# Attention scheduling in the two-layer hybrid encoder: placement of scores, normalisation and transposes, and release of the probability tiles

A Trainium2 kernel in Tile, reviewed for correctness before it was run.

## The reference

~~~python
import math
import jax, jax.numpy as jnp
from jax import lax
import numpy as np
D_MODEL = 2048
BATCH = 1
SEQ = 256
DEPTH = 2
ATT_HEAD_DIM = 64
ATT_SLOTS = 8
DILATION_PAIRS = ((128, 1), (512, 4), (2048, 16))
N_DIL = len(DILATION_PAIRS)
ATT_HEADS = ATT_SLOTS * N_DIL
ATT_WIDTH = ATT_HEADS * ATT_HEAD_DIM
ATT_OUT = ATT_SLOTS * ATT_HEAD_DIM
SSD_HEAD_DIM = 64
SSD_INNER = D_MODEL // 2
SSD_HEADS = SSD_INNER // SSD_HEAD_DIM
SSD_GROUPS = 2
SSD_HPG = SSD_HEADS // SSD_GROUPS
SSD_STATE = 128
SSD_CONV = 5
SSD_CHUNK = 128
CONV_CH = SSD_INNER + 2 * SSD_GROUPS * SSD_STATE
POOL_WINDOWS = (2, 4, 8, 16)
POOL_GROUP = D_MODEL // 16
POOL_WIDTH = POOL_GROUP * len(POOL_WINDOWS)
MIX_WIDTH = ATT_OUT + SSD_INNER + POOL_WIDTH
IN_SIZES = (ATT_WIDTH, ATT_WIDTH, ATT_WIDTH, SSD_INNER, CONV_CH, 2 * SSD_HEADS, POOL_WIDTH)
IN_WIDTH = sum(IN_SIZES)
D_FF = -(-8 * D_MODEL // (3 * 256)) * 256
RMS_EPS = 1e-6
NEG_INF = -1e30
kernel_name = "hybrid_dilated_ssd_pool_encoder"
def rms_norm(x, w):
    xf = x.astype(jnp.float32)
    y = xf * lax.rsqrt(jnp.mean(xf * xf, axis=-1, keepdims=True) + RMS_EPS)
    return (y * w.astype(jnp.float32)).astype(x.dtype)
def alibi_slopes():
    k = jnp.arange(1, ATT_HEADS + 1, dtype=jnp.float32)
    return (2.0 ** (-8.0 * k / ATT_HEADS)).reshape(N_DIL, ATT_SLOTS)
def dilated_window_attention(q, k, v, slopes, window, dilation):
    b, s, h, e = q.shape
    half = window // (2 * dilation)
    L = s // dilation
    nb = -(-L // half)
    Lp = nb * half
    def split(t):
        t = t.reshape(b, L, dilation, h, e).transpose(0, 2, 3, 1, 4)
        return jnp.pad(t, ((0, 0), (0, 0), (0, 0), (0, Lp - L), (0, 0)))
    def band(t):
        tp = jnp.pad(t, ((0, 0), (0, 0), (0, 0), (half, half), (0, 0))).reshape(b, dilation, h, nb + 2, half, e)
        return jnp.concatenate([tp[:, :, :, :-2], tp[:, :, :, 1:-1], tp[:, :, :, 2:]], axis=-2)
    qb = split(q).reshape(b, dilation, h, nb, half, e)
    kb = band(split(k))
    vb = band(split(v))
    scores = jnp.einsum('bdhiqe,bdhike->bdhiqk', qb, kb) * (e ** -0.5)
    qpos = jnp.arange(nb)[:, None] * half + jnp.arange(half)[None, :]
    kpos = jnp.arange(nb)[:, None] * half - half + jnp.arange(3 * half)[None, :]
    rel = kpos[:, None, :] - qpos[:, :, None]
    valid = (jnp.abs(rel) <= half) & (kpos[:, None, :] >= 0) & (kpos[:, None, :] < L)
    dist = (jnp.abs(rel) * dilation).astype(jnp.float32)
    scores = scores - slopes[:, None, None, None] * dist[None]
    scores = jnp.where(valid, scores, NEG_INF)
    m = jnp.max(scores, axis=-1, keepdims=True)
    p = jnp.exp(scores - m)
    l = jnp.sum(p, axis=-1, keepdims=True)
    o = jnp.einsum('bdhiqk,bdhike->bdhiqe', p, vb) / l
    lse = m[..., 0] + jnp.log(l[..., 0])
    o = o.reshape(b, dilation, h, Lp, e)[:, :, :, :L].transpose(0, 3, 1, 2, 4).reshape(b, s, h, e)
    lse = lse.reshape(b, dilation, h, Lp)[:, :, :, :L].transpose(0, 3, 1, 2).reshape(b, s, h)
    return o, lse
def ssd_scan(x, dt, a, bm, cm):
    bsz, s, g, h, p = x.shape
    n = bm.shape[-1]
    q = SSD_CHUNK
    c = s // q
    x = x.reshape(bsz, c, q, g, h, p)
    dt = dt.reshape(bsz, c, q, g, h)
    bm = bm.reshape(bsz, c, q, g, n)
    cm = cm.reshape(bsz, c, q, g, n)
    a_cs = jnp.cumsum((dt * a).transpose(0, 3, 4, 1, 2), axis=-1)
    lower = jnp.tril(jnp.ones((q, q), dtype=bool))
    diff = a_cs[..., :, None] - a_cs[..., None, :]
    seg = jnp.where(lower, jnp.exp(jnp.minimum(diff, 0.0)), 0.0)
    xdt = x * dt[..., None]
    cb = jnp.einsum('bclgn,bcsgn->bgcls', cm, bm)
    y_diag = jnp.einsum('bgcls,bghcls,bcsghp->bclghp', cb, seg, xdt)
    decay_states = jnp.exp(a_cs[..., -1:] - a_cs)
    states = jnp.einsum('bclgn,bghcl,bclghp->cbghpn', bm, decay_states, xdt)
    chunk_decay = jnp.exp(a_cs[..., -1]).transpose(3, 0, 1, 2)
    def step(carry, inp):
        st, dec = inp
        return carry * dec[..., None, None] + st, carry
    init = jnp.zeros((bsz, g, h, p, n), dtype=x.dtype)
    _, prev = lax.scan(step, init, (states, chunk_decay))
    y_off = jnp.einsum('bclgn,cbghpn,bghcl->bclghp', cm, prev, jnp.exp(a_cs))
    return (y_diag + y_off).reshape(bsz, s, g, h, p)
def ssd_mixer(z, xbc_raw, dt_raw, conv_w, conv_b, dt_bias, a_log, d_skip, norm_w):
    b, s, _ = z.shape
    pad = SSD_CONV // 2
    xbc = lax.conv_general_dilated(xbc_raw, conv_w.astype(jnp.float32)[:, None, :], window_strides=(1,),
                                   padding=[(pad, pad)], dimension_numbers=('NWC', 'WIO', 'NWC'),
                                   feature_group_count=CONV_CH)
    xbc = jax.nn.silu(xbc + conv_b.astype(jnp.float32))
    xs = xbc[..., :SSD_INNER].reshape(b, s, SSD_GROUPS, SSD_HPG, SSD_HEAD_DIM)
    gn = SSD_GROUPS * SSD_STATE
    bm = xbc[..., SSD_INNER:SSD_INNER + gn].reshape(b, s, SSD_GROUPS, SSD_STATE)
    cm = xbc[..., SSD_INNER + gn:].reshape(b, s, SSD_GROUPS, SSD_STATE)
    a = -jnp.exp(a_log.astype(jnp.float32)).reshape(2, SSD_GROUPS, SSD_HPG)
    dt = jax.nn.softplus(dt_raw.reshape(b, s, 2, SSD_GROUPS, SSD_HPG)
                         + dt_bias.astype(jnp.float32).reshape(2, SSD_GROUPS, SSD_HPG))
    flip = lambda t: t[:, ::-1]
    y_fwd = ssd_scan(xs, dt[:, :, 0], a[0], bm, cm)
    y_bwd = flip(ssd_scan(flip(xs), flip(dt[:, :, 1]), a[1], flip(bm), flip(cm)))
    y = y_fwd + y_bwd + xs * d_skip.astype(jnp.float32).reshape(SSD_GROUPS, SSD_HPG)[..., None]
    y = y.reshape(b, s, SSD_INNER) * jax.nn.silu(z)
    yg = y.reshape(b, s, SSD_GROUPS, SSD_INNER // SSD_GROUPS)
    yg = yg * lax.rsqrt(jnp.mean(yg * yg, axis=-1, keepdims=True) + RMS_EPS)
    return yg.reshape(b, s, SSD_INNER) * norm_w.astype(jnp.float32)
def multiscale_pool(u, pool_w, pool_scale):
    b, s, _ = u.shape
    cs = jnp.concatenate([jnp.zeros((b, 1, POOL_WIDTH), u.dtype), jnp.cumsum(u, axis=1)], axis=1)
    t = jnp.arange(s)
    outs = []
    for g, w in enumerate(POOL_WINDOWS):
        sl = slice(g * POOL_GROUP, (g + 1) * POOL_GROUP)
        lo = jnp.clip(t - w // 2, 0, s)
        hi = jnp.clip(t + w // 2, 0, s)
        cnt = (hi - lo).astype(jnp.float32)
        mean = (cs[:, hi, sl] - cs[:, lo, sl]) / cnt[None, :, None]
        outs.append(jnp.einsum('bsc,cd->bsd', mean - u[..., sl], pool_w[g].astype(jnp.float32)))
    return jnp.concatenate(outs, axis=-1) * pool_scale.astype(jnp.float32)
def hybrid_layer(x, norm1_w, w_in, conv_w, conv_b, dt_bias, a_log, d_skip, ssd_norm_w,
                 pool_w, pool_scale, w_out, norm2_w, w_gate, w_up, w_down):
    b, s, _ = x.shape
    h = rms_norm(x, norm1_w)
    proj = jnp.matmul(h, w_in).astype(jnp.float32)
    cuts = [int(c) for c in np.cumsum(IN_SIZES)[:-1]]
    q, k, v, z, xbc, dt_raw, u = jnp.split(proj, cuts, axis=-1)
    q = q.reshape(b, s, N_DIL, ATT_SLOTS, ATT_HEAD_DIM)
    k = k.reshape(b, s, N_DIL, ATT_SLOTS, ATT_HEAD_DIM)
    v = v.reshape(b, s, N_DIL, ATT_SLOTS, ATT_HEAD_DIM)
    slopes = alibi_slopes()
    outs, lses = [], []
    for gi, (window, dilation) in enumerate(DILATION_PAIRS):
        o, l = dilated_window_attention(q[:, :, gi], k[:, :, gi], v[:, :, gi], slopes[gi], window, dilation)
        outs.append(o)
        lses.append(l)
    wts = jax.nn.softmax(jnp.stack(lses, axis=-1), axis=-1)
    att = jnp.sum(jnp.stack(outs, axis=-1) * wts[:, :, :, None, :], axis=-1).reshape(b, s, ATT_OUT)
    ssd = ssd_mixer(z, xbc, dt_raw, conv_w, conv_b, dt_bias, a_log, d_skip, ssd_norm_w)
    pool = multiscale_pool(u, pool_w, pool_scale)
    mix = jnp.concatenate([att, ssd, pool], axis=-1).astype(x.dtype)
    x = x + jnp.matmul(mix, w_out)
    h = rms_norm(x, norm2_w)
    ff = jax.nn.silu(jnp.matmul(h, w_gate)) * jnp.matmul(h, w_up)
    return x + jnp.matmul(ff, w_down)
def setup_inputs(seed: int = 0) -> dict:
    key = jax.random.key(seed)
    ks = jax.random.split(key, 20)
    f32 = jnp.float32
    nrm = lambda k, shape, scale: jax.random.normal(k, shape, f32) * scale
    dt0 = jnp.exp(jax.random.uniform(ks[6], (DEPTH, 2, SSD_HEADS), f32) * (math.log(0.1) - math.log(0.001))
                  + math.log(0.001))
    return {
        "x": nrm(ks[0], (BATCH, SEQ, D_MODEL), 1.0),
        "norm1_w": 1.0 + nrm(ks[1], (DEPTH, D_MODEL), 0.02),
        "w_in": nrm(ks[2], (DEPTH, D_MODEL, IN_WIDTH), D_MODEL ** -0.5),
        "conv_w": nrm(ks[3], (DEPTH, SSD_CONV, CONV_CH), SSD_CONV ** -0.5),
        "conv_b": nrm(ks[4], (DEPTH, CONV_CH), 0.02),
        "dt_bias": dt0 + jnp.log(-jnp.expm1(-dt0)),
        "a_log": jnp.log(jax.random.uniform(ks[7], (DEPTH, 2, SSD_HEADS), f32, 1.0, 16.0)),
        "d_skip": 1.0 + nrm(ks[8], (DEPTH, SSD_HEADS), 0.02),
        "ssd_norm_w": 1.0 + nrm(ks[9], (DEPTH, SSD_INNER), 0.02),
        "pool_w": nrm(ks[10], (DEPTH, len(POOL_WINDOWS), POOL_GROUP, POOL_GROUP), POOL_GROUP ** -0.5),
        "pool_scale": 1.0 + nrm(ks[11], (DEPTH, POOL_WIDTH), 0.02),
        "w_out": nrm(ks[12], (DEPTH, MIX_WIDTH, D_MODEL), MIX_WIDTH ** -0.5),
        "norm2_w": 1.0 + nrm(ks[13], (DEPTH, D_MODEL), 0.02),
        "w_gate": nrm(ks[14], (DEPTH, D_MODEL, D_FF), D_MODEL ** -0.5),
        "w_up": nrm(ks[15], (DEPTH, D_MODEL, D_FF), D_MODEL ** -0.5),
        "w_down": nrm(ks[16], (DEPTH, D_FF, D_MODEL), D_FF ** -0.5),
        "final_norm_w": 1.0 + nrm(ks[17], (D_MODEL,), 0.02),
    }
def reference(x, norm1_w, w_in, conv_w, conv_b, dt_bias, a_log, d_skip, ssd_norm_w, pool_w, pool_scale,
              w_out, norm2_w, w_gate, w_up, w_down, final_norm_w):
    for l in range(DEPTH):
        x = hybrid_layer(x, norm1_w[l], w_in[l], conv_w[l], conv_b[l], dt_bias[l], a_log[l], d_skip[l],
                         ssd_norm_w[l], pool_w[l], pool_scale[l], w_out[l], norm2_w[l],
                         w_gate[l], w_up[l], w_down[l])
    return rms_norm(x, final_norm_w)
_drawn_inputs = setup_inputs
def setup_inputs(seed=0):
    import zlib
    import numpy as np
    out = dict(_drawn_inputs(seed))
    spreads = {}
    factors = {'d_skip': 6.145,
     'ssd_norm_w': 3.456,
     'pool_scale': 5.417,
     'norm2_w': 3.356,
     'final_norm_w': 2.826}
    for name, (base, spread) in spreads.items():
        noise = np.random.default_rng([zlib.crc32(name.encode()), seed]).standard_normal(out[name].shape)
        drawn = base * np.exp(spread * noise) if base else spread * noise
        out[name] = __import__('jax').numpy.asarray(drawn.astype(out[name].dtype))
    for name, factor in factors.items():
        out[name] = (out[name] * factor).astype(out[name].dtype)
    return out
~~~

## The kernel before

This version deadlocked:

~~~text
DeadlockException: Deadlock detected!
Tile raw_3611 (needed by I-3612, InstDMACopy from kernel.py::104) is waiting for a slot of tag 'raw' (without tag= or offset=, a tile's tag is its name) of pool 'rawp' (bufs=3); all of that tag's slots are held by raw_3396, raw_3480, raw_3551.
Tile pts_3465 (needed by I-3466, InstTensorCopy from kernel.py::587) is waiting for a slot of tag 't2' of pool 's2' (bufs=38); all of that tag's slots are held by mix_2248, mix_2251, mix_2325, mix_2328, mix_2804, mix_2807, mix_2847, mix_2868, mix_2871, mix_3198, plw_2904, pts_3432, rc_2906, rc_2907, s_3450, s_3457, v_1610, v_1612, v_1837, v_1839, v_2063, v_2065, xp_118, xp_121, xp_124, xp_127, xp_149, xp_152, xp_155, xp_158, xp_212, xp_215, xp_218, xp_221, xp_270, xp_273, xp_276, xp_279.
If the tiles on a line above must be live at the same time, raise bufs= for their tag or give some of them another tag.
  line 939, in kernel: with tile.TileContext(nc) as tc, ExitStack() as ctx:
~~~

~~~python
from contextlib import ExitStack
import numpy as np
import concourse.bass as bass
import concourse.tile as tile
from concourse import mybir
F32 = mybir.dt.float32
F32R = mybir.dt.float32r
AF = mybir.ActivationFunctionType
ALU = mybir.AluOpType
L = 2
T = 256
KT = 16
D = 2048
DFF = 5632
PARTS = (4, 4, 3)
ATT = 1536
INNER = 1024
EPS = 1e-6
SLOT_D = [2.0 ** (-(s + 1) / 3.0) for s in range(8)]
GROUP_C = [2.0 ** (-8.0 * g / 3.0) for g in range(3)]
P_N1, P_N2, P_CW, P_CB, P_SN, P_PS, P_DT, P_NUM = 0, 16, 32, 92, 104, 112, 116, 118
C_U, C_ONE, C_LW, C_ID, C_QS, C_NUM = 0, 128, 256, 384, 512, 516
LEAD = 3
RAW_AHEAD = 2
HELD = 2
HEADS_AT = 6
CONV_ORDER = (8, 9, 10, 11, 0, 1, 2, 3, 4, 5, 6, 7)
MIX_ATT = (8, 9, 10, 14)
MIX_POOL = (15, 13, 12, 11)
def trunk(ctx, tc, xT, xin, wall, par, fin, dsk, plw, cst, dtab, rcnt, out):
    nc = tc.nc
    PE, ACT, DVE, POOL = nc.tensor, nc.scalar, nc.vector, nc.gpsimd
    const = ctx.enter_context(tc.tile_pool(name="const", bufs=1))
    xres = ctx.enter_context(tc.tile_pool(name="xres", bufs=2))
    rawp = ctx.enter_context(tc.tile_pool(name="rawp", bufs=3))
    hlp = ctx.enter_context(tc.tile_pool(name="hlp", bufs=LEAD + 2))
    s2 = ctx.enter_context(tc.tile_pool(name="s2", bufs=38))
    s1 = ctx.enter_context(tc.tile_pool(name="s1", bufs=10))
    pp = ctx.enter_context(tc.tile_pool(name="pp", bufs=4))
    ep = ctx.enter_context(tc.tile_pool(name="ep", bufs=8))
    sm = ctx.enter_context(tc.tile_pool(name="sm", bufs=2))
    accp = ctx.enter_context(tc.tile_pool(name="accp", bufs=4, space=bass.MemoryType.PSUM))
    auxp = ctx.enter_context(tc.tile_pool(name="auxp", bufs=4, space=bass.MemoryType.PSUM))
    drp = ctx.enter_context(tc.tile_pool(name="drp", bufs=2, space=bass.MemoryType.DRAM))
    ctx.enter_context(tc.manual_schedule())
    def t2(name, dt=F32):
        return s2.tile([128, 512], dt, tag="t2", name=name)
    def t1(name, dt=F32):
        return s1.tile([128, 256], dt, tag="t1", name=name)
    def t3(name, dt=F32):
        return ep.tile([128, 3, T], dt, tag="e", name=name)
    def bank(name):
        return auxp.tile([128, 512], F32, tag="aux", name=name)
    units = []
    off = 0
    def add(kind, l, j, n=KT, **kw):
        nonlocal off
        w = n * 128
        units.append(dict(kind=kind, l=l, j=j, n=n, w=w, src=wall[off:off + 128 * w].rearrange("(p w) -> p w", p=128), **kw))
        off += 128 * w
    def build_units():
        for l in range(L):
            for j in range(8):
                add("z", l, j, q=j % 4, nq=4)
            add("dt", l, 0)
            for j in CONV_ORDER:
                add("xbc", l, j)
            for j in range(12):
                add("v", l, j, q=j % 4, nq=4)
            for j in range(24):
                add("qk", l, j)
            for j in (3, 2, 1, 0):
                add("u", l, j)
            for n in range(HELD):
                for q in range(3):
                    add("out", l, n, q=q, nq=4)
            for n in range(HELD):
                add("out", l, n, q=3, nq=4)
            for n in range(HELD, 4):
                for q in range(4):
                    add("out", l, n, q=q, nq=4)
            f0 = 0
            for p, nf in enumerate(PARTS):
                for f in range(f0, f0 + nf):
                    for kind in ("gate", "up"):
                        for q in range(4):
                            add(kind, l, f, q=q, nq=4)
                for n in range(4):
                    for q in range(nf):
                        add("down", l, n, q=q, nq=nf, part=p, f0=f0)
                f0 += nf
    build_units()
    NU = len(units)
    raw = {}
    halves = {}
    def load(i):
        if i < NU:
            u = units[i]
            raw[i] = rawp.tile([128, 2048], F32, tag="raw", name="raw")[:, :u["w"]]
            if i == 0:
                for c in range(0, 2048, 512):
                    nc.sync.dma_start(raw[i][:, c:c + 512], u["src"][:, c:c + 512])
            else:
                nc.sync.dma_start(raw[i], u["src"])
    def prep(hx):
        i, h = divmod(hx, 2)
        if i >= NU:
            return
        n = units[i]["n"]
        s = slice(0, (n + 1) // 2 * 128) if h == 0 else slice((n + 1) // 2 * 128, n * 128)
        w = s.stop - s.start
        hi = hlp.tile([128, 1024], F32R, tag="hi", name="whi")[:, :w]
        lo = hlp.tile([128, 1024], F32R, tag="lo", name="wlo")[:, :w]
        q = 512 if i == 0 else 1024
        for c in range(0, w, q):
            e = min(c + q, w)
            r = raw[i][:, s.start + c:s.start + e]
            ACT.copy(hi[:, c:e], r)
            DVE.tensor_tensor(lo[:, c:e], r, hi[:, c:e].bitcast(F32), op=ALU.subtract)
        halves[hx] = (hi, lo)
    xs = [xres.tile([128, D], F32, tag="xs", name="xs") for _ in range(2)]
    xt = {}
    def x_load(k):
        for kk in range(k, k + 4, 2):
            t = t2("xt")
            nc.sync.dma_start(t.rearrange("p (a b) -> p a b", a=2), xT[:, kk:kk + 2])
            xt[kk], xt[kk + 1] = t[:, :T], t[:, T:]
    epst = const.tile([128, 1], F32, name="epst")
    DVE.memset(epst, EPS)
    warm = const.tile([128, 1], F32, name="warm")
    ACT.activation(warm, epst, AF.Square)
    pr = const.tile([128, L, P_NUM], F32, name="pr")
    nc.sync.dma_start(pr, par)
    for i in range(RAW_AHEAD):
        x_load(4 * i)
        load(i)
    cs = const.tile([128, C_NUM], F32, name="cs")
    ds = const.tile([128, L, 16], F32, name="ds")
    dtb = const.tile([128, 2, 512], F32, name="dtb")
    def const_load(n):
        if n == 0:
            nc.sync.dma_start(cs, cst)
        elif n == 12:
            for c in range(2):
                nc.sync.dma_start(xs[c], xin[c])
        elif n == 4:
            nc.gpsimd.dma_start(ds, dsk.partition_broadcast(128))
            nc.sync.dma_start(dtb, dtab)
    triU = cs[:, C_U:C_U + 128]
    triL = cs[:, C_LW:C_LW + 128]
    ones = cs[:, C_ONE:C_ONE + 128]
    ident = cs[:, C_ID:C_ID + 128]
    st = {}
    def xpair(k, l, off, v=None):
        if k == 0:
            st["xp"] = [None] * KT
        t = t2("xp", F32R)
        v = xt[k] if v is None else v
        w = pr[:, l, off + k:off + k + 1]
        ACT.activation(t[:, :T], v, AF.Copy, scale=w)
        DVE.scalar_tensor_tensor(t[:, T:], v, w, t[:, :T].bitcast(F32), op0=ALU.mult, op1=ALU.subtract)
        st["xp"][k] = t
    def residual(n, accs):
        for c in range(2):
            x = xs[c][:, n * 512:n * 512 + 512]
            DVE.tensor_tensor(x, x, accs[c], op=ALU.add)
    def squares(n):
        if n == 0:
            st["ssq"] = sm.tile([128, 8], F32, name="ssq", bufs=1)
        for c in range(2):
            q = t2("sq")
            ACT.activation(q, xs[c][:, n * 512:n * 512 + 512], AF.Square, accum_out=st["ssq"][:, c * 4 + n:c * 4 + n + 1])
    def xtrans_feat(n, l, off, half):
        p = bank("xf")
        for b in range(2):
            f = (4 * n + 2 * half + b) * 128
            for c in range(2):
                PE.transpose(p[:, b * T + c * 128:b * T + c * 128 + 128], xs[c][:, f:f + 128], ident)
                yield
        for b in range(2):
            xpair(4 * n + 2 * half + b, l, off, p[:, b * T:b * T + T])
    def rstd_cols():
        r = sm.tile([128, T + 4], F32, name="rbc", bufs=1)
        q = r[:, T:T + 2]
        DVE.tensor_reduce(q, st["ssq"].rearrange("p (c n) -> p c n", c=2), axis=mybir.AxisListType.X, op=ALU.add)
        ACT.activation(q, q, AF.Sqrt, scale=1.0 / D, bias=epst)
        DVE.reciprocal(q, q)
        st["r"] = r
    def rstd_rows():
        r = st["r"]
        p = bank("rr")
        for c in range(2):
            PE.matmul(p[:, c * 128:c * 128 + 128], lhsT=r[:, T + c:T + c + 1].to_broadcast([128, 128]), rhs=ident,
                      start=True, stop=True)
            yield
        ACT.copy(r[:, :T], p[:, :T])
    def rstd_parity():
        r = st["r"]
        p = bank("rp")
        for c in range(2):
            PE.matmul(p[:, c:c + 1], lhsT=r[:, c:T:2], rhs=ident[:, :1], start=True, stop=True)
            yield
        DVE.tensor_copy(r[:, T + 2:T + 4], p[:, :2])
    def sqacc(k):
        if k == 0:
            st["sa"] = t1("sa")
            ACT.activation(st["sa"], xt[0], AF.Square)
        else:
            q = t1("sq")
            ACT.activation(q, xt[k], AF.Square)
            (DVE if k == KT - 1 else POOL).tensor_tensor(st["sa"], st["sa"], q, op=ALU.add)
    def stats_pe():
        p = bank("ss")
        sa = st["sa"]
        PE.matmul(p[:, :T], lhsT=ones, rhs=sa, start=True, stop=True)
        for c in range(2):
            PE.matmul(p[:, T + c:T + c + 1], lhsT=sa[:, c * 128:(c + 1) * 128], rhs=ones[:, :1],
                      start=True, stop=True)
            PE.matmul(p[:, T + 2 + c:T + 3 + c], lhsT=sa[:, c::2], rhs=ones[:, :1], start=True, stop=True)
        r = sm.tile([128, T + 4], F32, name="rbc", bufs=1)
        ACT.activation(r, p[:, :T + 4], AF.Sqrt, scale=1.0 / D, bias=epst)
        DVE.reciprocal(r, r)
        st["r"] = r
    def comb(acc, name="cd"):
        c = t1("cc")
        ACT.copy(c, acc[:, T:])
        d = t1(name)
        DVE.tensor_tensor(d, acc[:, :T], c, op=ALU.add)
        return d
    def weights(i, k):
        nh = (units[i]["n"] + 1) // 2
        hi, lo = halves[2 * i + k // nh]
        c = slice((k % nh) * 128, (k % nh) * 128 + 128)
        return hi[:, c], lo[:, c]
    def mm_tile(acc, w, rhs, first, last):
        hi, lo = w
        if not last:
            PE.matmul(acc, lhsT=hi, rhs=rhs, start=first, stop=False)
            side_slot()
        PE.matmul(acc[:, T:], lhsT=lo, rhs=rhs[:, :T], start=False, stop=False)
        side_slot()
        if last:
            PE.matmul(acc, lhsT=hi, rhs=rhs, start=False, stop=True)
    def mm_feature(i, operand, n, mid):
        acc = accp.tile([128, 512], F32, tag="acc", name="acc")
        for k in range(n):
            mid(k)
            mm_tile(acc, weights(i, k), operand(k), k == 0, k == n - 1)
        del halves[2 * i], halves[2 * i + 1]
        return acc
    def mm_token(i, operand, parity, mid):
        u = units[i]
        q, nq = u["q"], u["nq"]
        key = u["kind"], u["j"] if u["kind"] not in ("z", "v") else u["j"] // 4
        if q == 0:
            st["tacc", key] = [accp.tile([128, 512], F32, tag="acc", name="acc") for _ in range(2)]
        accs = st["tacc", key]
        for kk in range(4):
            for k in range(4 * kk, 4 * kk + 4):
                mid(k)
            hi, lo = halves[2 * i + kk // 2]
            s = slice((kk % 2) * 512, (kk % 2) * 512 + 512)
            xk = operand(4 * q + kk)
            for c in range(2):
                if parity:
                    xh, xl = xk[:, c:T:2], xk[:, T + c:2 * T:2]
                else:
                    xh, xl = xk[:, c * 128:c * 128 + 128], xk[:, T + c * 128:T + c * 128 + 128]
                a = accs[c]
                first, last = (q == 0 and kk == 0), (q == nq - 1 and kk == 3)
                PE.matmul(a, lhsT=xh, rhs=hi[:, s], start=first, stop=False)
                PE.matmul(a, lhsT=xh, rhs=lo[:, s], start=False, stop=False)
                side_slot()
                PE.matmul(a, lhsT=xl, rhs=hi[:, s], start=False, stop=last)
                side_slot()
        del halves[2 * i], halves[2 * i + 1]
        return st.pop(("tacc", key)) if q == nq - 1 else None
    sched = {}
    def at(step, fn, *a, pos=6):
        sched.setdefault(step, []).append((pos, fn, a))
    active = []
    def run_side(step, k):
        todo = [t for t in sched.get(step, []) if t[0] == k]
        if todo:
            sched[step] = [t for t in sched[step] if t[0] != k]
            if not sched[step]:
                del sched[step]
        for _, fn, a in todo:
            g = fn(*a)
            if g is not None:
                active.append(g)
    def side_slot():
        if active:
            try:
                next(active[0])
            except StopIteration:
                active.pop(0)
                side_slot()
    def side_flush():
        while active:
            side_slot()
    def dt_evac(l, acc):
        S = st["ssd"]
        r = st["r"]
        c = t1("dc")
        ACT.copy(c[:32], acc[:32, T:])
        ta, tb = t3("dta"), t3("dtb")
        x, w, u = (ta[:, n] for n in range(3))
        ln, e, da = (tb[:, n] for n in range(3))
        DVE.tensor_tensor(x[:32], acc[:32, :T], c[:32], op=ALU.add)
        DVE.tensor_tensor(x[:32], x[:32], r[:32, :T], op=ALU.mult)
        DVE.tensor_scalar(x[:32], x[:32], pr[:32, l, P_DT:P_DT + 1], None, op0=ALU.add)
        DVE.scalar_tensor_tensor(w[:32], x[:32], -1.0, x[:32], op0=ALU.mult, op1=ALU.min)
        S.update(xv=x, w=w, u=u, ln=ln, ev=e, da=da)
    def dt_exp(l):
        S = st["ssd"]
        w = S["w"]
        ACT.activation(w[:32], w[:32], AF.Exp)
        ea = sm.tile([128, 1], F32, name="ea")
        ACT.activation(ea[:32], pr[:32, l, P_DT + 1:P_DT + 2], AF.Exp)
        S["ea"] = ea
    def dt_ln():
        S = st["ssd"]
        u, ln = S["u"], S["ln"]
        DVE.tensor_scalar(u[:32], S["w"][:32], 1.0, None, op0=ALU.add)
        ACT.activation(ln[:32], u[:32], AF.Ln)
    def dt_fin():
        S = st["ssd"]
        x, w, u, ea, ln, e, da = (S.pop(n) for n in ("xv", "w", "u", "ea", "ln", "ev", "da"))
        DVE.tensor_scalar(e[:32], u[:32], -1.0, None, op0=ALU.add)
        DVE.tensor_tensor(e[:32], w[:32], e[:32], op=ALU.subtract)
        DVE.reciprocal(u[:32], u[:32])
        DVE.tensor_tensor(e[:32], e[:32], u[:32], op=ALU.mult)
        DVE.tensor_tensor(e[:32], e[:32], ln[:32], op=ALU.add)
        dt = w
        DVE.scalar_tensor_tensor(dt[:32], x[:32], 0.0, e[:32], op0=ALU.max, op1=ALU.add)
        DVE.tensor_scalar(da[:32], dt[:32], ea[:32], -1.0, op0=ALU.mult, op1=ALU.mult)
        S["dt"], S["da"] = dt, da
    def dt_cols():
        S = st["ssd"]
        p = bank("dtp")
        for n, src in enumerate((S["dt"], S["da"])):
            for c in range(2):
                o = (2 * n + c) * 32
                PE.transpose(p[:, o:o + 32], src[:32, c * 128:(c + 1) * 128], ident[:32, :32])
                yield
        dc = sm.tile([128, 4, 32], F32, name="dcol")
        DVE.tensor_copy(dc, p[:, :128].rearrange("p (a b) -> p a b", a=4))
        S["dcol"] = dc
        del S["dt"], S["da"]
    def cumsums():
        S = st["ssd"]
        dc = S["dcol"]
        p = bank("cum")
        for c in range(2):
            a = dc[:, 2 + c]
            PE.matmul(p[:, c * 32:c * 32 + 16], lhsT=triU, rhs=a[:, :16], start=True, stop=True)
            yield
            PE.matmul(p[:, c * 32 + 16:c * 32 + 32], lhsT=triL, rhs=a[:, 16:], start=True, stop=True)
            yield
        PE.matmul(p[:, 64:80], lhsT=ones, rhs=dc[:, 2, :16], start=True, stop=True)
        yield
        PE.matmul(p[:, 80:96], lhsT=ones, rhs=dc[:, 3, 16:], start=True, stop=True)
        yield
        q = bank("cumr")
        for c in range(2):
            a = dc[:, 2 + c]
            PE.matmul(q[:16, c * 128:c * 128 + 128], lhsT=a[:, :16], rhs=triU, start=True, stop=True)
            yield
            PE.matmul(q[:16, T + c * 128:T + c * 128 + 128], lhsT=a[:, 16:], rhs=triL, start=True, stop=True)
            yield
        ac = sm.tile([128, 2, 32], F32, name="acol")
        DVE.tensor_copy(ac, p[:, :64].rearrange("p (a b) -> p a b", a=2))
        nb = sm.tile([128, 32], F32, name="nbias")
        DVE.tensor_tensor(nb[:, :16], p[:, 64:80], ac[:, 0, :16], op=ALU.subtract)
        DVE.tensor_tensor(nb[:, 16:], p[:, 80:96], ac[:, 1, 16:], op=ALU.subtract)
        rows = t2("rows")
        ACT.copy(rows[:16], q[:16])
        dr = drp.tile([16, 512], F32, name="rowd")
        nc.gpsimd.dma_start(dr, rows[:16])
        S.update(ac=ac, nb=nb, dr=dr)
    def conv(l, j, acc):
        S = st["ssd"]
        d = comb(acc)
        pad = pp.tile([128, 272], F32, tag="pad", name="pad")
        POOL.memset(pad[:, 0:2], 0.0)
        POOL.memset(pad[:, T + 2:T + 4], 0.0)
        POOL.tensor_tensor(pad[:, 2:T + 2], d, st["r"][:, :T], op=ALU.mult)
        S["pad", j] = pad
    def conv_tap0(l, j):
        S = st["ssd"]
        a = t1("cv")
        w = P_CW + 5 * j
        ACT.activation(a, S["pad", j][:, 0:T], AF.Copy, scale=pr[:, l, w:w + 1])
        S["cv", j] = a
    def conv_taps(l, j):
        S = st["ssd"]
        pad, a = S.pop(("pad", j)), S["cv", j]
        w = P_CW + 5 * j
        for m in range(1, 5):
            DVE.scalar_tensor_tensor(a, pad[:, m:m + T], pr[:, l, w + m:w + m + 1], a, op0=ALU.mult, op1=ALU.add)
    def conv_silu(l, j):
        S = st["ssd"]
        if j < 8:
            o = t1("xf")
            S["xf", j] = o
        else:
            g = (j - 8) % 2
            if j < 10:
                S["bc", g] = t2("bc")
            o = S["bc", g][:, (j - 8) // 2 * T:(j - 8) // 2 * T + T]
        ACT.activation(o, S.pop(("cv", j)), AF.Silu, bias=pr[:, l, P_CB + j:P_CB + j + 1])
    def cb(g):
        S = st["ssd"]
        bc = S.pop(("bc", g))
        p = bank("cb")
        for c in range(2):
            PE.matmul(p[:, c * T:(c + 1) * T], lhsT=bc[:, c * 128:(c + 1) * 128], rhs=bc[:, T:], start=True, stop=True)
            yield
        m = t2("cbm")
        m2 = t1("cbm2")
        DVE.tensor_tensor(m[:, :T], p[:, :T], cs[:, C_U:C_U + T], op=ALU.mult)
        DVE.tensor_tensor(m[:, T:T + 128], p[:, T + 128:], triU, op=ALU.mult)
        DVE.tensor_tensor(m[:, T + 128:], p[:, :128], triL, op=ALU.mult)
        DVE.tensor_tensor(m2, p[:, T:], cs[:, C_ONE:C_ONE + T], op=ALU.mult)
        S["cb", g] = (m, m2)
    def xtrans(j):
        S = st["ssd"]
        xf = S.pop(("xf", j))
        g = j // 4
        if j % 4 == 0:
            for c in range(2):
                S["x", c, g] = t2("xs")
        p = bank("xt")
        for c in range(2):
            PE.transpose(p[:, c * 128:(c + 1) * 128], xf[:, c * 128:(c + 1) * 128], ident)
            yield
        o = (j % 4) * 128
        ACT.copy(S["x", 0, g][:, o:o + 128], p[:, :128])
        DVE.tensor_copy(S["x", 1, g][:, o:o + 128], p[:, 128:256])
    def row_load(h):
        S = st["ssd"]
        t = t2("rowb")
        nc.gpsimd.dma_start(t, S["dr"][h].partition_broadcast(128))
        S["row", h] = t
    def decay(h):
        S = st["ssd"]
        row = S.pop(("row", h))
        e = t3("e").rearrange("p a (c b) -> p (a c) b", c=2)
        ac = S["ac"]
        f, b = h, 16 + h
        POOL.tensor_scalar(e[:, 0], row[:, 0:128], ac[:, 0, f:f + 1], 0.0, op0=ALU.subtract, op1=ALU.min)
        POOL.tensor_scalar(e[:, 2], row[:, 128:256], ac[:, 1, f:f + 1], 0.0, op0=ALU.subtract, op1=ALU.min)
        POOL.tensor_scalar(e[:, 3], row[:, 256:384], ac[:, 0, b:b + 1], 0.0, op0=ALU.subtract, op1=ALU.min)
        POOL.tensor_scalar(e[:, 5], row[:, 384:512], ac[:, 1, b:b + 1], 0.0, op0=ALU.subtract, op1=ALU.min)
        S["e", h] = (e, row)
    def decay_exp(h):
        S = st["ssd"]
        e, row = S["e", h]
        nb = S["nb"]
        f, b = h, 16 + h
        ACT.activation(e[:, 1], row[:, 128:256], AF.Exp, bias=nb[:, f:f + 1])
        ACT.activation(e[:, 4], row[:, 256:384], AF.Exp, bias=nb[:, b:b + 1])
        for o in (0, 3):
            v = e[:, o:o + 3:2]
            ACT.activation(v, v, AF.Exp)
        S["e", h] = e
    def gmat(h):
        S = st["ssd"]
        e = S["e", h]
        m, m2 = S["cb", h // 8]
        dc = S["dcol"]
        f, b = h, 16 + h
        def stt(o, s, msk):
            DVE.scalar_tensor_tensor(o, o, s, msk, op0=ALU.mult, op1=ALU.mult)
        ef = e.rearrange("p a b -> p (a b)")
        stt(ef[:, 0:256], dc[:, 0, f:f + 1], m[:, 0:256])
        stt(ef[:, 256:384], dc[:, 1, f:f + 1], m[:, 256:384])
        stt(ef[:, 384:512], dc[:, 0, b:b + 1], m[:, 384:512])
        stt(ef[:, 512:768], dc[:, 1, b:b + 1], m2)
        DVE.tensor_tensor(e[:, 0:3:2], e[:, 0:3:2], e[:, 3:6:2], op=ALU.add)
    def ymm(h):
        S = st["ssd"]
        e = S.pop(("e", h))
        g, hh = divmod(h, 8)
        if hh == 0:
            S["y", g] = [bank("y") for _ in range(2)]
        s = slice(hh * 64, hh * 64 + 64)
        x0, x1 = S["x", 0, g][:, s], S["x", 1, g][:, s]
        for c, (b0, b1) in enumerate(((0, 4), (1, 2))):
            y = S["y", g][c]
            PE.matmul(y[:, s], lhsT=e[:, b0], rhs=x0, start=True, stop=False)
            yield
            PE.matmul(y[:, s], lhsT=e[:, b1], rhs=x1, start=False, stop=True)
            yield
    def z_evac(g, accs):
        S = st["ssd"]
        for c in range(2):
            z = t2("zs")
            ACT.activation(z, accs[c], AF.Silu, scale=st["r"][:, T + c:T + c + 1])
            S["z", c, g] = z
    def gate_skip(l, g):
        S = st["ssd"]
        for c in range(2):
            x = S["x", c, g].rearrange("p (h e) -> p h e", h=8)
            POOL.tensor_tensor(x, x, ds[:, l, g * 8:g * 8 + 8].to_broadcast([128, 8, 64]), op=ALU.mult)
    def gate_mul(g):
        S = st["ssd"]
        ss = S["ss", g] = sm.tile([128, 2], F32, name="yss")
        for c in range(2):
            x, z = S.pop(("x", c, g)), S["z", c, g]
            DVE.tensor_tensor(x, S["y", g][c], x, op=ALU.add)
            DVE.tensor_tensor(z, z, x, op=ALU.mult)
            ACT.activation(x, z, AF.Square, accum_out=ss[:, c:c + 1])
        S.pop(("y", g))
    def gate_norm(g):
        S = st["ssd"]
        q = sm.tile([128, 2], F32, name="ysq")
        ACT.activation(q, S.pop(("ss", g)), AF.Sqrt, scale=1.0 / 512, bias=epst)
        rr = sm.tile([128, 2], F32, name="yr")
        DVE.reciprocal(rr, q)
        for c in range(2):
            z = S["z", c, g]
            DVE.tensor_scalar(z, z, rr[:, c:c + 1], None, op0=ALU.mult)
    def gate2(l, g, half):
        S = st["ssd"]
        p = bank("yt")
        for b in range(2):
            o = (2 * half + b) * 128
            for c in range(2):
                PE.transpose(p[:, b * T + c * 128:b * T + c * 128 + 128], S["z", c, g][:, o:o + 128], ident)
                yield
        for b in range(2):
            kt = g * 4 + 2 * half + b
            t = t2("mix", F32R)
            w = pr[:, l, P_SN + kt:P_SN + kt + 1]
            v = p[:, b * T:(b + 1) * T]
            ACT.activation(t[:, :T], v, AF.Copy, scale=w)
            DVE.scalar_tensor_tensor(t[:, T:], v, w, t[:, :T].bitcast(F32), op0=ALU.mult, op1=ALU.subtract)
            st["mix"][kt] = t
        if half == 1:
            for c in range(2):
                del S["z", c, g]
    def v_evac(g, accs):
        for c in range(2):
            t = t2("v")
            col = T + c if g == 0 else T + 2 + c
            ACT.activation(t, accs[c], AF.Copy, scale=st["r"][:, col:col + 1])
            st["v", g, c] = t
    def qk_evac(pair, m, acc):
        if m % 3 == 0:
            st["qk", pair, m // 3] = t3("qk")
        d = comb(acc)
        o = st["qk", pair, m // 3][:, m % 3]
        if m < 3:
            DVE.scalar_tensor_tensor(o, d, cs[:, C_QS + pair:C_QS + pair + 1], st["r"][:, :T],
                                     op0=ALU.mult, op1=ALU.mult)
        else:
            DVE.tensor_tensor(o, d, st["r"][:, :T], op=ALU.mult)
    def att_a(pair, c):
        q, k = st["qk", pair, 0], st["qk", pair, 1]
        p = [bank("sc") for _ in range(2)]
        for o, n, m in ((0, T, 0), (T, 128, 1), (T + 128, 128, 2)):
            for sl in range(2):
                a = slice(64 * sl, 64 * sl + 64)
                PE.matmul(p[sl][:, o:o + n], lhsT=q[a, m, c::2], rhs=k[a, m] if m == 0 else k[a, m, c::2],
                          start=True, stop=True)
        if c == 1:
            del st["qk", pair, 0], st["qk", pair, 1]
        for sl in range(2):
            s = t2("s")
            mx = sm.tile([128, 4], F32, tag="mx", name="mx", bufs=6)
            DVE.tensor_tensor_reduce(s, p[sl], dtb[:, c], scale=SLOT_D[2 * pair + sl], scalar=-3e38, op0=ALU.add,
                                     op1=ALU.max, accum_out=mx[:, 0:1])
            DVE.tensor_scalar(mx[:, 1:2], mx[:, 0:1], -1.0, None, op0=ALU.mult)
            ACT.activation(s, s, AF.Exp, bias=mx[:, 1:2], accum_out=mx[:, 2:3])
            DVE.reciprocal(mx[:, 3:4], mx[:, 2:3])
            DVE.tensor_scalar(s, s, mx[:, 3:4], None, op0=ALU.mult)
            st["p", pair, sl, c] = s
    def att_b(pair, sl, c):
        s = st["p", pair, sl, c]
        p = bank("pt")
        for b in range(4):
            PE.transpose(p[:, b * 128:b * 128 + 128], s[:, b * 128:b * 128 + 128], ident)
            yield
        t = t2("pts")
        ACT.copy(t, p)
        st["p", pair, sl, c] = t
    def att_c(pair, c):
        if c == 0:
            st["op", pair] = bank("op")
        p = st["op", pair]
        pt = [st.pop(("p", pair, sl, c)) for sl in range(2)]
        vs = (st["v", 0, 0], st["v", 0, 1], st["v", 1, c], st["v", 2, c])
        for b in range(4):
            for sl in range(2):
                h = (2 * pair + sl) * 64
                PE.matmul(p[64 * sl:64 * sl + 64, c * 128:c * 128 + 128], lhsT=vs[b][:, h:h + 64],
                          rhs=pt[sl][:, b * 128:b * 128 + 128], start=(b == 0), stop=(b == 3))
        if c == 0:
            return
        del st["op", pair]
        t = t2("mix", F32R)
        pv = p[:, :T].rearrange("p (c j) -> p j c", c=2)
        hv = t[:, :T].rearrange("p (j c) -> p j c", c=2)
        lv = t[:, T:].rearrange("p (j c) -> p j c", c=2)
        ACT.copy(hv, pv)
        DVE.tensor_tensor(lv, pv, hv.bitcast(F32), op=ALU.subtract)
        st["mix"][MIX_ATT[pair]] = t
        if pair == 3:
            for g in range(3):
                for c in range(2):
                    del st["v", g, c]
    def pool_load(l):
        t = t2("plw")
        nc.gpsimd.dma_start(t, plw[l])
        st["plw"] = t
        st["rc"] = [t2("rc") for _ in range(2)]
        for n in range(2):
            nc.gpsimd.dma_start(st["rc"][n], rcnt[n].partition_broadcast(128))
    def pool_evac(g, acc):
        d = comb(acc)
        up = pp.tile([128, 272], F32, tag="pad", name="pad")
        POOL.memset(up[:, 0:8], 0.0)
        POOL.memset(up[:, T + 8:T + 16], 0.0)
        DVE.tensor_tensor(up[:, 8:T + 8], d, st["r"][:, :T], op=ALU.mult)
        a = up
        lo, hi = 0, 272
        for m in range(g + 1):
            b = pp.tile([128, 272], F32, tag="pad2", name="pad2", bufs=2)
            sh = (1, 0) if m == 0 else (1 << (m - 1), 1 << (m - 1))
            lo, hi = lo + sh[0], hi - sh[1]
            POOL.tensor_tensor(b[:, lo:hi], a[:, lo - sh[0]:hi - sh[0]], a[:, lo + sh[1]:hi + sh[1]], op=ALU.add)
            a = b
        m = t1("pm")
        POOL.tensor_tensor(m, a[:, 8:T + 8], st["rc"][g // 2][:, (g % 2) * T:(g % 2) * T + T], op=ALU.mult)
        POOL.tensor_tensor(m, m, up[:, 8:T + 8], op=ALU.subtract)
        st["pm", g] = m
    def pool_mm(l, g):
        m = st.pop(("pm", g))
        p = bank("pl")
        PE.matmul(p[:, :T], lhsT=st["plw"][:, g * 128:g * 128 + 128], rhs=m, start=True, stop=True)
        yield
        t = t2("mix", F32R)
        w = pr[:, l, P_PS + g:P_PS + g + 1]
        ACT.activation(t[:, :T], p[:, :T], AF.Copy, scale=w)
        DVE.scalar_tensor_tensor(t[:, T:], p[:, :T], w, t[:, :T].bitcast(F32), op0=ALU.mult, op1=ALU.subtract)
        st["mix"][MIX_POOL[g]] = t
        if g == 0:
            del st["plw"], st["rc"]
    def ff_up(f, accs):
        st["fv"] = []
        for c in range(2):
            v = t2("fv")
            DVE.scalar_tensor_tensor(v, accs[c], st["r"][:, T + c:T + c + 1], st["sg"][c], op0=ALU.mult, op1=ALU.mult)
            st["fv"].append(v)
        del st["sg"]
    def ff_trans(f, half, fv):
        p = bank("ft")
        for b in range(2):
            o = (2 * half + b) * 128
            for c in range(2):
                PE.transpose(p[:, b * T + c * 128:b * T + c * 128 + 128], fv[c][:, o:o + 128], ident)
                yield
        for b in range(2):
            t = t2("ffp", F32R)
            v = p[:, b * T:b * T + T]
            ACT.copy(t[:, :T], v)
            DVE.tensor_tensor(t[:, T:], v, t[:, :T].bitcast(F32), op=ALU.subtract)
            st["ff", 4 * f + 2 * half + b] = t
    def fin_load():
        st["fw"] = [t2("fw") for _ in range(4)]
        for n in range(4):
            nc.gpsimd.dma_start(st["fw"][n], fin[n * 512:n * 512 + 512].partition_broadcast(128))
    def fin_weight(n):
        for c in range(2):
            x = xs[c][:, n * 512:n * 512 + 512]
            POOL.tensor_tensor(x, x, st["fw"][n], op=ALU.mult)
    def final():
        q = sm.tile([128, 2], F32, name="fsq")
        DVE.tensor_reduce(q, st["ssq"].rearrange("p (c n) -> p c n", c=2), axis=mybir.AxisListType.X, op=ALU.add)
        ACT.activation(q, q, AF.Sqrt, scale=1.0 / D, bias=epst)
        r = sm.tile([128, 2], F32, name="fr")
        DVE.reciprocal(r, q)
        for c in range(2):
            x = xs[c][:, 1536:]
            DVE.scalar_tensor_tensor(x, x, r[:, c:c + 1], st["fw"][3], op0=ALU.mult, op1=ALU.mult)
            (nc.sync if c == 0 else nc.scalar).dma_start(out[c][:, 1536:], x)
        for c, a, b, on_act in ((0, 0, 512, True), (1, 0, 512, False), (0, 512, 1024, True), (1, 512, 1536, False),
                                (0, 1024, 1536, True)):
            x = xs[c][:, a:b]
            if on_act:
                ACT.activation(x, x, AF.Copy, scale=r[:, c:c + 1])
            else:
                DVE.tensor_scalar(x, x, r[:, c:c + 1], None, op0=ALU.mult)
            nc.sync.dma_start(out[c][:, a:b], x)
    def evac(i, acc):
        u = units[i]
        kind, l, j = u["kind"], u["l"], u["j"]
        if kind == "dt":
            dt_evac(l, acc)
            at(i + 2, dt_exp, l, pos="b")
            at(i + 3, dt_ln, pos="b")
            at(i + 4, dt_fin, pos="a")
            at(i + 5, dt_cols)
            at(i + 7, cumsums)
            st["mix"] = [None] * 16
        elif kind == "xbc":
            conv(l, j, acc)
            at(i + 2, conv_tap0, l, j, pos="c")
            at(i + 3, conv_taps, l, j, pos="a")
            at(i + 4, conv_silu, l, j, pos="b")
            if j < 8:
                at(i + 5, xtrans, j)
            elif j == 11:
                at(i + 5, cb, 0)
                at(i + 6, cb, 1)
            if j == HEADS_AT:
                b = i + 2
                for h in range(16):
                    at(b + h - (0 if h == 0 else 1), row_load, h, pos="a")
                    at(b + h + 1, decay, h, pos="a")
                    at(b + h + 1, decay_exp, h, pos="b")
                    at(b + h + 2, gmat, h, pos="b")
                    at(b + h + 3, ymm, h)
                b += 1
                for g in range(2):
                    at(b + 8 * g + 10, gate_skip, l, g, pos="a")
                    at(b + 8 * g + 11, gate_mul, g, pos="c")
                    at(b + 8 * g + 12, gate_norm, g, pos="b")
                    at(b + 8 * g + 13, gate2, l, g, 0)
                    at(b + 8 * g + 14, gate2, l, g, 1)
        elif kind == "z":
            if j == 3:
                st["ssd"] = {}
            if j % 4 == 3:
                if i == 3:
                    at(i + 2, z_evac, 0, acc, pos="c")
                else:
                    z_evac(j // 4, acc)
        elif kind == "v":
            if j % 4 == 3:
                v_evac(j // 4, acc)
        elif kind == "qk":
            pair, m = divmod(j, 6)
            qk_evac(pair, m, acc)
            if m == 5:
                b = i + 3 if pair == 0 else i + 2
                for c in range(2):
                    at(b + c, att_a, pair, c, pos=9)
                    for sl in range(2):
                        at(b + c + 1, att_b, pair, sl, c, pos=5)
                    at(b + c + 2, att_c, pair, c, pos=2)
        elif kind == "u":
            if j == 3:
                pass
            pool_evac(j, acc)
            at(i + 2, pool_mm, l, j, pos=11)
        elif kind == "out":
            residual(j, acc)
            squares(j)
            at(i + 2, xtrans_feat, j, l, P_N2, 0, pos=2)
            at(i + 2, xtrans_feat, j, l, P_N2, 1, pos=10)
            if j == 3:
                at(i + 3, rstd_cols, pos="b")
        elif kind == "gate":
            st["sg"] = []
            for c in range(2):
                s = t2("sg")
                ACT.activation(s, acc[c], AF.Silu, scale=st["r"][:, T + c:T + c + 1])
                st["sg"].append(s)
        elif kind == "up":
            ff_up(j, acc)
            fv = st.pop("fv")
            at(i + 2, ff_trans, j, 0, fv, pos=2)
            at(i + 2, ff_trans, j, 1, fv, pos=10)
        elif kind == "down":
            residual(j, acc)
            if u["part"] == len(PARTS) - 1:
                squares(j)
                if l + 1 < L:
                    at(i + 2, xtrans_feat, j, l + 1, P_N1, 0, pos=2)
                    at(i + 2, xtrans_feat, j, l + 1, P_N1, 1, pos=10)
                    if j == 3:
                        at(i + 3, rstd_cols, pos="b")
                        at(i + 4, rstd_rows, pos=2)
                        at(i + 5, rstd_parity, pos=2)
                else:
                    if j == 0:
                        ACT.activation(warm, epst, AF.Sqrt)
                        fin_load()
                    if j < 3:
                        fin_weight(j)
            if j == 3:
                for f in range(4 * u["f0"], 4 * (u["f0"] + u["nq"])):
                    del st["ff", f]
    for k in range(4):
        xpair(k, 0, P_N1)
    prep(0)
    prep(1)
    prev = None
    for i, u in enumerate(units):
        kind, l, j = u["kind"], u["l"], u["j"]
        if i + RAW_AHEAD < 4:
            x_load(4 * (i + RAW_AHEAD))
        load(i + RAW_AHEAD)
        const_load(i)
        run_side(i, "a")
        if i < 3:
            for k in range(4 * i + 4, 4 * i + 8):
                xpair(k, 0, P_N1)
        for h in (2 * i + 2, 2 * i + 3, 2 * i + 4):
            if 2 <= h < 8 and h == 2 * i + 4 or h > 8 and h == 2 * i + 2:
                continue
            prep(h)
        run_side(i, "b")
        if i < 4:
            for k in range(4 * i, 4 * i + 4):
                sqacc(k)
        if prev is not None:
            evac(i - 1, prev)
        run_side(i, "c")
        run_side(i, "d")
        if kind == "qk" and j == 12:
            pool_load(l)
        mid = lambda k, step=i: run_side(step, k)
        if kind in ("z", "v", "out", "gate", "up", "down"):
            if kind == "out":
                operand = lambda k: st["mix"][k]
            elif kind == "down":
                operand = lambda k, f0=u["f0"]: st["ff", 4 * f0 + k]
            else:
                operand = lambda k: st["xp"][k]
            prev = mm_token(i, operand, kind == "v" and j >= 4, mid)
        else:
            prev = mm_feature(i, lambda k: st["xp"][k], u["n"], mid)
        side_flush()
        assert i not in sched, (i, sched[i])
        if l == 0 and kind == "z" and j == 4:
            stats_pe()
            xt.clear()
    evac(NU - 1, prev)
    final()
def _constants():
    p = np.arange(128)
    c = np.zeros((128, C_NUM), np.float32)
    c[:, C_U:C_U + 128] = p[:, None] <= p[None, :]
    c[:, C_ONE:C_ONE + 128] = 1.0
    c[:, C_LW:C_LW + 128] = p[:, None] >= p[None, :]
    c[:, C_ID:C_ID + 128] = np.eye(128)
    for j in range(4):
        c[:64, C_QS + j] = 0.125 / SLOT_D[2 * j]
        c[64:, C_QS + j] = 0.125 / SLOT_D[2 * j + 1]
    d = np.full((128, 2, 512), -1e30, np.float64)
    for k in range(2):
        t = 2 * p + k
        s = np.arange(T)
        r = np.abs(t[:, None] - s[None, :])
        d[:, k, :T] = np.where(r <= 64, -r * GROUP_C[0], -1e30)
        r = np.abs(t[:, None] - t[None, :])
        d[:, k, T:T + 128] = np.where(r % 4 == 0, -r * GROUP_C[1], -1e30)
        d[:, k, T + 128:] = np.where(r % 16 == 0, -r * GROUP_C[2], -1e30)
    s = np.arange(T)
    n = [np.minimum(s + w // 2, T) - np.maximum(s - w // 2, 0) for w in (2, 4, 8, 16)]
    rc = (1.0 / np.stack(n)).astype(np.float32).reshape(2, 512)
    return c, d.astype(np.float32), rc
def _feature(w):
    k, n = w.shape[0] // 128, w.shape[1] // 128
    return w.reshape(k, 128, n, 128).transpose(2, 1, 0, 3).reshape(n, 128, k * 128)
def _token(w):
    q, n = w.shape[0] // 512, w.shape[1] // 512
    return w.reshape(q, 4, 128, n, 512).transpose(3, 0, 2, 1, 4).reshape(n, q, 128, 2048)
def _pack(inp):
    out = []
    put = lambda a: out.append(np.ascontiguousarray(a).reshape(-1))
    for l in range(L):
        w = inp["w_in"][l]
        q, k, v, z, xbc, dt, u = np.split(w, np.cumsum([ATT, ATT, ATT, INNER, 1536, 32])[:6], axis=1)
        put(_token(z))
        dtp = np.zeros((D, 128), np.float32)
        dtp[:, :32] = dt
        put(_feature(dtp))
        put(_feature(xbc)[list(CONV_ORDER)])
        put(_token(v))
        qf, kf = _feature(q), _feature(k)
        for p in range(4):
            put(qf[[p, 4 + p, 8 + p]])
            put(kf[[p, 4 + p, 8 + p]])
        put(_feature(u)[::-1])
        rows = [None] * KT
        for n in range(8):
            rows[n] = 4 + n
        for n in range(4):
            rows[MIX_ATT[n]] = n
            rows[MIX_POOL[n]] = 12 + n
        o = _token(inp["w_out"][l].reshape(KT, 128, D)[rows].reshape(D, D))
        for n in range(HELD):
            put(o[n][:3])
        for n in range(HELD):
            put(o[n][3])
        put(o[HELD:])
        g, up = _token(inp["w_gate"][l]), _token(inp["w_up"][l])
        gu = np.stack([g, up], axis=1)
        f0 = 0
        for n in PARTS:
            put(gu[f0:f0 + n])
            put(_token(inp["w_down"][l][f0 * 512:(f0 + n) * 512]))
            f0 += n
    return np.concatenate(out)
def kernel(**inputs):
    import concourse.bacc as bacc
    from concourse.bass_utils import run_bass_kernel_spmd
    inp = {k: np.ascontiguousarray(v) for k, v in inputs.items()}
    wall = _pack(inp)
    par = np.zeros((128, L, P_NUM), np.float32)
    for l in range(L):
        def cols(a):
            return a.reshape(-1, 128).T
        par[:, l, P_N1:P_N1 + 16] = cols(inp["norm1_w"][l])
        par[:, l, P_N2:P_N2 + 16] = cols(inp["norm2_w"][l])
        par[:, l, P_CW:P_CW + 60] = inp["conv_w"][l].reshape(5, 12, 128).transpose(2, 1, 0).reshape(128, 60)
        par[:, l, P_CB:P_CB + 12] = cols(inp["conv_b"][l])
        par[:, l, P_SN:P_SN + 8] = cols(inp["ssd_norm_w"][l])
        par[:, l, P_PS:P_PS + 4] = cols(inp["pool_scale"][l])
        par[:32, l, P_DT] = inp["dt_bias"][l].reshape(32)
        par[:32, l, P_DT + 1] = inp["a_log"][l].reshape(32)
    cst, dtab, rcnt = _constants()
    arrays = dict(
        xT=np.ascontiguousarray(inp["x"][0].reshape(T, KT, 128).transpose(2, 1, 0)),
        xin=inp["x"][0].reshape(2, 128, D), wall=wall, par=par,
        fin=inp["final_norm_w"],
        dsk=inp["d_skip"],
        plw=np.ascontiguousarray(inp["pool_w"].transpose(0, 2, 1, 3).reshape(L, 128, 512)),
        cst=cst, dtab=dtab, rcnt=rcnt,
    )
    nc = bacc.Bacc("TRN2", target_bir_lowering=False, num_devices=1)
    aps = [nc.dram_tensor(n, a.shape, mybir.dt.from_np(a.dtype), kind="ExternalInput").ap() for n, a in arrays.items()]
    aps.append(nc.dram_tensor("out", (2, 128, D), F32, kind="ExternalOutput").ap())
    with tile.TileContext(nc) as tc, ExitStack() as ctx:
        trunk(ctx, tc, *aps)
    r = run_bass_kernel_spmd(nc, [arrays], core_ids=[0])
    return np.ascontiguousarray(r.results[0]["out"].reshape(1, T, D))
~~~

## The change

The change reshapes the attention pipeline so that it fits the 38 slots of tag `t2`. The score and exponential stage `att_a` moves from position 13's predecessor, 9, to 13, so that the transposes of the previous query parity finish first. The reciprocal and scaling move into `att_n`, which runs at the start of the next step, before the transposes need its result. `att_c` drops its probability tiles before it asks for the `mix` tile.

~~~diff
--- before.py
+++ after.py
@@ -573,8 +573,12 @@
             DVE.tensor_tensor_reduce(s, p[sl], dtb[:, c], scale=SLOT_D[2 * pair + sl], scalar=-3e38, op0=ALU.add,
                                      op1=ALU.max, accum_out=mx[:, 0:1])
             DVE.tensor_scalar(mx[:, 1:2], mx[:, 0:1], -1.0, None, op0=ALU.mult)
             ACT.activation(s, s, AF.Exp, bias=mx[:, 1:2], accum_out=mx[:, 2:3])
+            st["p", pair, sl, c] = (s, mx)
+    def att_n(pair, c):
+        for sl in range(2):
+            s, mx = st["p", pair, sl, c]
             DVE.reciprocal(mx[:, 3:4], mx[:, 2:3])
             DVE.tensor_scalar(s, s, mx[:, 3:4], None, op0=ALU.mult)
             st["p", pair, sl, c] = s
     def att_b(pair, sl, c):
@@ -596,8 +600,9 @@
             for sl in range(2):
                 h = (2 * pair + sl) * 64
                 PE.matmul(p[64 * sl:64 * sl + 64, c * 128:c * 128 + 128], lhsT=vs[b][:, h:h + 64],
                           rhs=pt[sl][:, b * 128:b * 128 + 128], start=(b == 0), stop=(b == 3))
+        del pt
         if c == 0:
             return
         del st["op", pair]
         t = t2("mix", F32R)
@@ -746,9 +751,10 @@
             qk_evac(pair, m, acc)
             if m == 5:
                 b = i + 3 if pair == 0 else i + 2
                 for c in range(2):
-                    at(b + c, att_a, pair, c, pos=9)
+                    at(b + c, att_a, pair, c, pos=13)
+                    at(b + c + 1, att_n, pair, c, pos="a")
                     for sl in range(2):
                         at(b + c + 1, att_b, pair, sl, c, pos=5)
                     at(b + c + 2, att_c, pair, c, pos=2)
         elif kind == "u":
~~~

## The check

The check is the build for the chip, then a run in the instruction-level simulator with its race detector on. The run must end, and the outputs must be finite and agree with the reference within bounds. The ways it can end:

A. it passes
B. a data race: two accesses to the same memory (SBUF, PSUM or DRAM) that nothing orders, a PSUM bank conflict among them
C. a semaphore race: a wait that different increments can meet, or an increment or clear that is not ordered with a wait and can change what the wait sees
D. deadlock or hang: instructions wait on each other for ever, whether the build finds the cycle, the simulator stops, or the run times out
E. NaN or inf turns up in an output or on the way
F. wrong values: finite, but they differ from the reference by more than the check allows
G. a read of memory that was never written or still holds another tile's data, or an access out of bounds
H. the build refuses the kernel: no space, an operand or instruction that the hardware rules do not allow, or a check of the builder such as low-precision accumulation
I. the chip stops the program with an error

## The review, before the run

**Slots of tag `t2` (38): the greatest risk.** The old report lists 16 `xp`, 6 `v`, 10 `mix`, `plw`, two `rc`, one `pts` and two `s`. The base in pair 2 is therefore 35, with three slots free. That list lacks the `s` whose four transposes had been issued, although `st` still referred to it. Slots thus go back after the last accessor, whatever Python still holds, and `del pt` has little effect.

The old cycle: `att_a` at position 9 took both new `s` slots before the second `pts` of the previous parity was written. ACT waited there. PE needed that `pts` in `att_c` before it could free anything.

New order: `att_b` enters at 5 and has two side slots per k. The first `pts` is emitted at k=7 and the second at k=9, both before `att_a` at 13.

Let Q be the first qk step.
- Pair 0: SSD still holds two `z`. The peak is about 32.
- Pair 1: base 34, two `pts`, two `s`, exactly 38.
- Pair 2, step Q+20: 35 + 2 `pts` + 2 `s` = 39. The second `s` must wait on DVE, so this is the place that deserves the least trust.
- Pair 3: base 36, so the first two `s` make 38. At step Q+26 `rc[1]` is finished after `pool_evac(2)`. The two `pts` and pool `mix` then make 38, and both new `s` wait.

**Does the wait in pair 2 end?** It ends when PE runs `att_c(2, 0)` at Q+21, position 2.
- Weights: step i prepares halves 2i+3 and 2i+4, so everything for Q+21 was queued on ACT and DVE before the blocked instruction.
- Accumulator: `accp` has four banks, and the one from Q+19 was evacuated earlier in Q+20.
- `aux`: one `sc` bank is still held and `op` is a second; the `pt` banks are already copied out.
- Both `pts` copies precede the blocked Exp in ACT order, and no other `t2` tile is first written in between.

PE therefore reaches `att_c`, frees two `pts`, and DVE continues. The old report shows SP holding `raw_3551`, issued beyond the blocked `pts_3465`, so engines do advance independently.

**Pair 3.** Step Q+27 is the last `u` unit. Its k=0 and k=1 matmuls free `xp[0]` and `xp[1]`, then `att_c(3, 0)` frees two `pts`. Two `sc` banks plus `op` make three of four. No cycle.

**After attention, never reached by the old build.**
- `out`: 16 `mix`, up to 12 new `xp` and two `sq` fit. Both held outputs use exactly four accumulators.
- Feed-forward: 16 `xp`, 16 `ffp` and two `fv` make 34, with `sg` gone.
- Layer 1 repeats layer 0 without the `xt` tiles. `rbc` and `ssq`, each with one slot, have no remaining reader when rewritten.

**Order and data of the new stage.** `att_n` at `"a"` of step b+c+1 follows the Exp of step b+c and precedes `att_b` at 5. The tuple in `st["p", pair, sl, c]` is replaced by `s` before `att_b` reads it. `mx` has six slots and needs at most four. Position 13 exists in both `mm_feature` and `mm_token`, so the assertion on `sched` holds. The arithmetic is unchanged.

**Readiness of `mix`.** Index 14 is written in the first `out` step and index 15 in the second. Quarter 3 starts at the seventh. `rows` in `_pack` matches `MIX_ATT` and `MIX_POOL`.

**PSUM.** In `att_c` the two heads write different quadrant pairs. The start at c=1 clears written-bits but not the finished c=0 data, as the Trainium skill's "PSUM — Partial Sum Buffer" states. No second group is open in those quadrants.

**Space.** The pools come to about 211,900 bytes per partition. The Trainium skill's "SBUF — State Buffer" gives about 208 KiB usable, 212,992 bytes. It fits, and the change adds no tile.

**Numerics.** The joint softmax over 512 columns equals the log-sum-exp mix of the three dilations. Masked entries exponentiate to zero and every row includes its own position. The hi/lo split keeps fp32-like accuracy.

Chances: A 81, B 2, C 1, D 9, E 1, F 3, G 1, H 2, I 0.
Forecast: A

## The result

The version passed the check. It also gave the right result on a Trainium2 chip.

## Why

**The old report fixes the arithmetic.** Its list of 38 holders is 16 `xp`, 6 `v`, 10 `mix`, `plw`, 2 `rc`, 1 `pts` and 2 `s`. Ten `mix` tiles mean eight from the SSD part and two attention pairs, so the stop lies in pair 2 of layer 0. Without attention's short-lived tiles the base is 35. Two `pts` plus two `s` make 39, one too many.

**The old cycle, in code order.** `pts_3432` comes first, then `s_3450` and `s_3457`, then `pts_3465`. That fits `att_a` at `pos=9`. The two `att_b` generators start at 5 with two side slots per k. The first ends at k=7 and the second in the first side slot of k=9, just after `mid(9)` ran `att_a`.

So the later tile, `pts_3465`, waited for earlier holders. `pts_3432` is freed by `att_c(2, 0)`, later still, whose interleaved `sl` loop also reads `pts_3465`. The two `s` are freed by transposes queued on PE behind that `att_c`. The `raw_3611` line follows from this: ACT, stuck on the `pts` copy, could not prepare weights and release `raw` slots.

**The new order makes a different tile the 39th.** With `at(b + c, att_a, pair, c, pos=13)` both `pts` copies precede the new scores. Counting from the first qk unit Q of a layer, pair 2's tight step is Q+20, and the tile that would wait is its second `s`, on DVE. Its release is `att_c(2, 0)` at Q+21, position 2.

What PE needs before that point was written earlier in code:
- Both `pts` copies precede position 13.
- Weight halves 2(Q+21) and 2(Q+21)+1 were prepared at the head of steps Q+19 and Q+20.
- The accumulator ring has four banks, one per feature unit, emptied a step later.
- In `aux`, at most two `sc` banks and `op` are held, three of four.

The waiter therefore depends only on work that is not behind it.

**Pair 3 is tighter by count.** The base is 36. At Q+26 `rc[1]` has had its last use in `pool_evac(2, …)`. Two `pts` and the pool `mix` bring the total to 38, and two new `s` follow. The last `u` unit, Q+27, frees `xp[0]` and `xp[1]` with its first matmuls, then `att_c(3, 0)` frees two `pts`.

**The split stage keeps its data straight.** `att_n` at `"a"` of step b+c+1 replaces the tuple `(s, mx)` by `s` before `att_b` reads it at 5. Had `att_n` been placed after 5, `att_b` would have sliced a tuple and tracing would have stopped. The reciprocal and scaling are the same operations as before.

**What would have broken it.** Any position at or before 9 for `att_a` puts the scores ahead of the second `pts` again. The earlier version shows position 9 failing.

**What the runs do not settle.** The position, `att_n` and `del pt` arrived together; none was run alone. By reading, the position is enough: the old list already lacked the two earlier `s`, one of which `att_b` still referred to when it asked for `pts_3465`. The pass shows that every wait ended, but prints no slot counts, so the waits at Q+20 and Q+26 are calculated, not observed.

## On a chip

A simulator pass alone may leave real activation-table error open: the Trainium skill's "ScalarE: Activation LUTs" reports measured `exp` error up to 165 ULP, and this kernel leans on `Exp`, `Silu`, `Sqrt` and `Ln`. Here the result on a Trainium2 chip was also right, which settles it for the inputs of that run only; nothing shown covers other inputs.

## The review in hindsight

The forecast was right. The deciding step was the count "35 + 2 `pts` + 2 `s` = 39" followed by the question whether the wait ends, answered by "Both `pts` copies precede the blocked Exp in ACT order" and by checking weights, accumulators and `aux` banks up to `att_c(2, 0)`. It did not stop at a demand above 38, which by itself would have suggested another deadlock.

The reading of the old list was also sound: the missing `s` tiles show that slots return after the last accessor. That supports the low weight given to `del pt`, although no run isolates it.

One gap: the review did not say what `att_n` contributes to breaking the cycle. By reading it adds nothing to that, since in pair 2 the second score tile would wait for the same `att_c` with or without it. This was not run.

## What to carry to other kernels

When a deadlock report lists the slot holders, rebuild the count from it and ask which tile becomes the one too many after the change. Demand above `bufs` is not by itself a deadlock: check whether anything that the waiting tile's release depends on (operands, weights, PSUM banks) is queued behind the waiter, directly or through another engine that waits on it. When generators are interleaved into a matmul loop, count side slots to find where each tile is really first written, because the starting position alone does not show it.
